# A change to a kernel

A Trainium2 kernel in Tile for eight cores. Each change is traced through the code before it is run; then its result is given, and at the end why.

## The inputs

From the reference program:

~~~python
D_MODEL = 1024
BATCH = 1
SEQ = 1024
DEPTH = 1
GRID_W = 64
CTX_LEN = 256
CHUNK = 128
Q_BLOCK = 128
EPS = 1e-6
ROPE_THETA = 10000.0
N_MOD = 6
A_HEADS = 4
A_HEAD_DIM = 64
A_WIDTH = A_HEADS * A_HEAD_DIM
ATT_Q_HEADS = 8
ATT_KV_HEADS = 2
ATT_HEAD_DIM = 64
ATT_REP = ATT_Q_HEADS // ATT_KV_HEADS
ATT_WIDTH = ATT_Q_HEADS * ATT_HEAD_DIM
ATT_KV_WIDTH = ATT_KV_HEADS * ATT_HEAD_DIM
ATT_SCALE = ATT_HEAD_DIM ** -0.5
ROPE_AXIS_DIM = ATT_HEAD_DIM // 2
ROPE_AXIS_FREQS = ROPE_AXIS_DIM // 2
C_WIDTH = 256
D_MIX = A_WIDTH + ATT_WIDTH + C_WIDTH
D_FF = 2816
OFF_AU = 0
OFF_AV = OFF_AU + A_WIDTH
OFF_Q = OFF_AV + A_WIDTH
OFF_K = OFF_Q + ATT_WIDTH
OFF_V = OFF_K + ATT_KV_WIDTH
OFF_CB = OFF_V + ATT_KV_WIDTH
OFF_CC = OFF_CB + C_WIDTH
OFF_CH = OFF_CC + C_WIDTH
D_IN = OFF_CH + C_WIDTH
kernel_name = "hybrid_parallel_heads_diffusion_trunk"
_first_inputs = setup_float32
~~~

The reference program's inputs, by name, type and shape, before any split over the cores:

~~~text
x: bfloat16 [1, 1024, 1024]
c: bfloat16 [1, 1024]
ctx: bfloat16 [1, 256, 1024]
c_ctx: bfloat16 [1024]
w_mod: bfloat16 [1, 1024, 6144]
b_mod: bfloat16 [1, 6144]
norm1_g: bfloat16 [1, 1024]
w_in: bfloat16 [1, 1024, 2048]
q_norm_g: bfloat16 [1, 64]
k_norm_g: bfloat16 [1, 64]
gmlp_w: bfloat16 [1, 4, 128, 128]
gmlp_b: bfloat16 [1, 4, 128]
conv_c_w: bfloat16 [1, 3, 256]
w_out: bfloat16 [1, 1024, 1024]
norm2_g: bfloat16 [1, 1024]
ffn_up: bfloat16 [1, 1024, 5632]
ffn_conv_w: bfloat16 [1, 3, 5632]
ffn_down: bfloat16 [1, 2816, 1024]
final_g: bfloat16 [1024]
~~~

## The kernel

This version passes the check below. Parts that the changes do not touch are left out, as marked.

~~~python
import numpy as np
import ml_dtypes
from contextlib import ExitStack
from concourse import mybir, bass
from concourse.libnrt import PhysicalAddress, get_dma_mask_from_physical, logical_to_physical_core_id
BF = mybir.dt.bfloat16
F32 = mybir.dt.float32
ALU = mybir.AluOpType
AF = mybir.ActivationFunctionType
AX = mybir.AxisListType
PSUM = bass.MemoryType.PSUM
G8 = [list(range(8))]
EPS = 1e-6
DEPTH = 3
def input_shard_spec():
    return {}
def _tables():
    t = np.arange(1024)
    row, col = (t // 64).astype(np.float64), (t % 64).astype(np.float64)
    inv = 10000.0 ** (-2.0 * np.arange(16) / 32.0)
    ang = np.stack([row[:, None] * inv, col[:, None] * inv], axis=1)
    c, s = np.cos(ang), np.sin(ang)
    cf = np.stack([c, c], axis=2).reshape(1024, 64)
    sf = np.stack([-s, s], axis=2).reshape(1024, 64)
    return np.concatenate([cf, sf], axis=1).astype(np.float32)
def _masks():
    m = np.zeros((8, 18), np.float32)
    for r in range(8):
        if r > 0:
            m[r, r - 1] = 1.0
            m[r, 16] = 1.0
        if r < 7:
            m[r, 8 + r + 1] = 1.0
            m[r, 17] = 1.0
    return m
def kernel(tc, ins, outs):
# ... lines 37 to 57 left out
    SYNC = mybir.DependencyInfo(mybir.DependencyClass.Sync, mybir.DependencyReason.DATA)
    def after(a, b):
        tc.add_manual_dep(a.ins, b.ins.name, SYNC, reason="order")
    es = ExitStack()
    with es:
        es.enter_context(tc.manual_schedule())
        wp = es.enter_context(tc.sbuf_pool(name="wp", bufs=1))
        cp = es.enter_context(tc.sbuf_pool(name="cp", bufs=1))
        er_cm = tc.sbuf_pool(name="er", bufs=1)
        er = er_cm.__enter__()
        ps1 = tc.tile_pool(name="ps1", bufs=1, space=PSUM)
        p1 = ps1.__enter__()
        win = wp.tile([128, 8, 2048], BF, name="win", offset=0)
        wm1 = wp.tile([128, 8, 256], BF, name="wm1", offset=32768)
        wm2 = wp.tile([128, 8, 512], BF, name="wm2", offset=36864)
        wout = wp.tile([128, 8, 1024], BF, name="wout", offset=45056)
        cx = [wp.tile([128, 1024], BF, name=f"cx{t}", offset=135168 + 2048 * t) for t in range(2)]
        cv = er.tile([128, 2, 8], BF, name="cv")
        xt = cp.tile([128, 1024], BF, name="xt")
        ident = cp.tile([128, 128], BF, name="ident")
        stream = []
        def wload(dst, src, hold=None):
            d = sp.dma_start(dst, src)
            if len(stream) >= DEPTH:
                after(d, stream[-DEPTH])
            if hold is not None:
                after(d, hold)
            stream.append(d)
# ... lines 86 to 89 left out
        r1 = er.tile([10, 128], BF, name="r1")
# ... lines 91 to 97 left out
        qg = cp.tile([128, 2, 64], BF, name="qg")
        pool.dma_start(qg[:, 0, :], ins["q_norm_g"][0:1, :].partition_broadcast(128))
        pool.dma_start(qg[:, 1, :], ins["k_norm_g"][0:1, :].partition_broadcast(128))
        rope = er.tile([128, 128], F32, name="rope")
        pool.dma_start(rope[:], rope_d[bass.ds(pid * 128, 128), :])
        mk = cp.tile([128, 18], F32, name="mk")
        pool.dma_start(mk[:], mask_d[bass.ds(pid, 1), :].partition_broadcast(128))
        r2 = er.tile([18, 128], BF, name="r2")
# ... lines 106 to 108 left out
        ones = cp.tile([128, 128], BF, name="ones")
        dve.memset(ones[:], 1.0)
        wz = cp.tile([128, 512], BF, name="wz")
        dve.memset(wz[:], 0.0)
        epsb = cp.tile([128, 1], F32, name="epsb")
        dve.memset(epsb[:], EPS)
        one = cp.tile([128, 1], F32, name="one")
        dve.memset(one[:], 1.0)
        wps = p1.tile([128, 512], F32, name="wps")
        def warm(n, dst=None):
            for _ in range(n):
                pe.matmul(wps[:] if dst is None else dst, lhsT=ones[:], rhs=wz[:], start=True, stop=True)
        def rsq(dst, src):
            act.activation(dst, src, AF.Ln, bias=epsb[0:src.shape[0], :])
            return act.activation(dst, dst, AF.Exp, scale=-0.5)
        th = er.tile([128, 2, 8], F32, name="th")
        dve.tensor_scalar(th[:], cv[:], -1.0, 80.0, ALU.mult, ALU.min)
        ssq = cp.tile([128, 4], F32, name="ssq")
        rs = cp.tile([128, 4], F32, name="rs")
        junk = cp.tile([128, 1024], BF, name="junk")
        sc = cp.tile([128, 2, 8], BF, name="sc")
# ... lines 130 to 138 left out
        r1t = cp.tile([128, 10], F32, name="r1t")
        g1n, bm1 = r1t[:, 0:8], r1t[:, 8:10]
        xn = wp.tile([128, 1024], BF, name="xn", offset=129536)
        cxn = [wp.tile([128, 1024], BF, name=f"cxn{t}", offset=139264 + 2048 * t) for t in range(2)]
        hT = er.tile([128, 8, 130], BF, name="hT")
        hcT = wp.tile([128, 8, 256], BF, name="hcT", offset=147456)
        xT = cp.tile([128, 8, 128], BF, name="xT")
        xnT = er.tile([128, 8, 128], BF, name="xnT")
        cxT = wp.tile([128, 8, 256], BF, name="cxT", offset=143360)
        def trans8(src, dsts, engs):
            for half in range(2):
                tp = p1.tile([128, 4, 128], BF, name="tp", tag="tp", bufs=4)
                for k in range(4):
                    kk = half * 4 + k
                    pe.transpose(tp[:, k, :], src[:, kk * 128:(kk + 1) * 128], ident[:])
                (act.copy if engs[half] else dve.tensor_copy)(dsts(half), tp[:])
        dve.tensor_scalar(cxn[0][:], cx[0][:], rs[:, 2:3], None, ALU.mult)
        xni = dve.tensor_scalar(xn[:], xt[:], rs[:, 0:1], None, ALU.mult)
        r1p = p1.tile([128, 10], BF, name="r1p", tag="tp", bufs=4)
        pe.transpose(r1p[:], r1[:], ident[0:10, 0:10])
        dve.tensor_copy(r1t[:], r1p[:])
        gm = p1.tile([128, 2, 2], F32, name="gm", tag="pj", bufs=3)
# ... lines 161 to 163 left out
        m1 = cp.tile([128, 2, 2], F32, name="m1")
        M1 = cp.tile([128, 8, 2, 2], F32, name="M1")
        m1i = dve.tensor_tensor(m1[:], gm[:], bm1.unsqueeze(2).to_broadcast([128, 2, 2]), ALU.add)
        with tc.collective(replica_groups=G8, shared_outs=[M1[:]], sems=1) as cc:
            inc = cc.remote_dma_broadcast_einops(M1[:], m1[:], remote_sem=cc.sems[0], repeat="R p t v -> S p R t v")
            cc.wait_inc(cc.sems[0], inc, acquire=[M1[:]])
        win_q = win[:, :, 512:1024]
        wload(cx[1][:], ctx_d[128:256, :], hold=m1i)
        for k in range(2):
            wload(win[:, k * 4:k * 4 + 4, 512:1024], win_v[:, k * 4:k * 4 + 4, 512:1024])
        r3 = er.tile([44, 3, 128], BF, name="r3")
        pool.dma_start(r3[:], f_cw.rearrange("w (t p) -> t w p", p=128))
        gw = er.tile([128, 4, 128], BF, name="gw")
        pool.dma_start(gw[:], ins["gmlp_w"][0].rearrange("h p q -> p h q"))
        rc = er.tile([128, 2, 2, 64], F32, name="rc")
        for i in (1, 0):
            s_ = 0.125 if i == 0 else 1.0
            dve.scalar_tensor_tensor(rc[:, i, 0, :], rope[:, 0:64], s_, qg[:, i, :], ALU.mult, ALU.mult)
            gsw = qg[:, i, :].rearrange("p (a h f) -> p a h f", a=2, h=2)
            osw = rc[:, i, 1, :].rearrange("p (a h f) -> p a h f", a=2, h=2)
            rsw = rope[:, 64:128].rearrange("p (a h f) -> p a h f", a=2, h=2)
            for hh in range(2):
                dve.scalar_tensor_tensor(osw[:, :, hh, :], rsw[:, :, hh, :], s_, gsw[:, :, 1 - hh, :], ALU.mult, ALU.mult)
        trans8(xn, lambda h: xnT[:, h * 4:h * 4 + 4, :], (0, 0))
        trans8(cxn[0], lambda h: cxT[:, h * 4:h * 4 + 4, 0:128], (1, 1))
        trans8(xt, lambda h: xT[:, h * 4:h * 4 + 4, :], (1, 0))
        warm(3)
        M1v = M1[:].rearrange("p r t v -> p (r t) v")
        A1 = cp.tile([128, 8, 2], F32, name="A1")
        dve.scalar_tensor_tensor(A1[:], M1v[:, 8:16, :], 1.0, g1n.unsqueeze(2).to_broadcast([128, 8, 2]), ALU.add, ALU.mult)
        def modul(dst, src, k, v, on_act):
            if on_act:
                act.activation(dst, src, AF.Identity, scale=A1[:, k, v:v + 1], bias=M1v[:, k, v:v + 1])
            else:
                dve.tensor_scalar(dst, src, A1[:, k, v:v + 1], M1v[:, k, v:v + 1], ALU.mult, ALU.add)
        for k in range(8):
            modul(hT[:, k, 1:129], xnT[:, k, :], k, 0, k % 3 == 1)
        act.activation(junk[:], cx[1][:], AF.Square, scale=1.0 / 32, accum_out=ssq[:, 3:4])
        kv = p1.tile([128, 256], F32, name="kv", tag="pj", bufs=3)
        for k in range(8):
            pe.matmul(kv[:], lhsT=hT[:, k, 1:129], rhs=win[:, k, 1024:1280], start=(k == 0), stop=(k == 7))
        kvs = cp.tile([128, 272], BF, name="kvs")
        KV = cp.tile([128, 8, 272], BF, name="KV")
        for e in range(2):
            pool.tensor_copy(kvs[:, 256 + 8 * e:264 + 8 * e], hT[:, :, 1 + 127 * e])
        def rope_pre(e, dst, src, b_, nh, i):
            av_ = dst.rearrange("p (h d) -> p h d", d=64)
            s3 = src.rearrange("p (h d) -> p h d", d=64)
            e.tensor_tensor(av_, s3, rc[:, i, 0, :].unsqueeze(1).to_broadcast([128, nh, 64]), ALU.mult)
            s5 = src.rearrange("p (h a t f) -> p h a t f", a=2, t=2, f=16)
            b5 = b_.rearrange("p (h a t f) -> p h a t f", a=2, t=2, f=16)
            r4 = rc[:, i, 1, :].rearrange("p (a t f) -> p a t f", a=2, t=2)
            for t in range(2):
                e.tensor_tensor(b5[:, :, :, t, :], s5[:, :, :, 1 - t, :],
                                r4[:, :, t, :].unsqueeze(1).to_broadcast([128, nh, 2, 16]), ALU.mult)
            return e.tensor_tensor(dst, dst, b_, ALU.add)
        s1 = er.tile([128, 16], F32, name="s1")
        kvf = er.tile([128, 256], F32, name="kvf")
        act.copy(kvf[:], kv[:])
        for g in range(2):
            act.activation(junk[:, g * 64:g * 64 + 64], kvf[:, g * 64:g * 64 + 64], AF.Square, scale=0.125, accum_out=s1[:, 12 + g:13 + g])
        pool.tensor_copy(kvs[:, 128:256], kvf[:, 128:256])
        kn = er.tile([128, 128], F32, name="kn")
        kr = er.tile([128, 128], BF, name="kr")
        rb = er.tile([128, 512], F32, name="rb")
        rope_pre(dve, kn[:], kvf[:, 0:128], rb[:, 0:128], 2, 1)
        rsq(s1[:, 12:14], s1[:, 12:14])
        rsq(rs[:, 3:4], ssq[:, 3:4])
        dve.tensor_tensor(kr[:].rearrange("p (h d) -> p h d", d=64), kn[:].rearrange("p (h d) -> p h d", d=64),
                          s1[:, 12:14].unsqueeze(2).to_broadcast([128, 2, 64]), ALU.mult)
        dve.tensor_scalar(cxn[1][:], cx[1][:], rs[:, 3:4], None, ALU.mult)
        warm(3)
        tk = p1.tile([128, 128], BF, name="tk", tag="tp", bufs=4)
        pe.transpose(tk[:], kr[:], ident[:])
        kvi = dve.tensor_copy(kvs[:, 0:128], tk[:])
        with tc.collective(replica_groups=G8, shared_outs=[KV[:]], sems=1) as cc:
            inc = cc.remote_dma_broadcast_einops(KV[:], kvs[:], remote_sem=cc.sems[0], repeat="R p f -> S p R f")
            cc.wait_inc(cc.sems[0], inc, acquire=[KV[:]])
        gbr = cp.tile([4, 128], BF, name="gbr")
        pool.dma_start(gbr[:], ins["gmlp_b"][0])
        selt = cp.tile([4, 2, 128], BF, name="selt")
        pool.dma_start(selt[:], sel_d[:, :, :])
        for c in (256, 0, 1280, 1536, 1792):
            wload(win[:, :, c:c + 256], win_v[:, :, c:c + 256], hold=kvi if c == 256 else None)
        wm2_v = w_mod[:, bass.ds(pid * 512 + 2048, 512)].rearrange("(p j) n -> p j n", p=128)
        for h in range(2):
            wload(wm2[:, h * 4:h * 4 + 4, :], wm2_v[:, h * 4:h * 4 + 4, :])
        wout_v = w_out.rearrange("(k p) n -> p k n", p=128)
        for h in range(4):
# ... lines 253 to 256 left out
        def load_up(i, hold=None):
            t = wp.tile([128, 8, 2, 256], BF, name=f"wup{i}", offset=45056 + 16384 + i * 8192)
            for a in range(2):
                wload(t[:, :, a, :], up_v[:, :, a, i * 256:(i + 1) * 256], hold=hold if a == 0 else None)
            wup.append(t)
        def load_dn(i):
            t = wp.tile([128, 2, 1024], BF, name=f"wdn{i}", offset=i * 4096)
            wload(t[:], dn_v[:, 2 * i:2 * i + 2, :])
            wdn.append(t)
        qf = er.tile([128, 512], F32, name="qf")
        qn = wp.tile([128, 512], F32, name="qn", offset=133120)
        qr = er.tile([128, 512], BF, name="qr")
        sq = er.tile([128, 512], F32, name="sq")
        trans8(cxn[1], lambda h: cxT[:, h * 4:h * 4 + 4, 128:256], (1, 1))
        qp = p1.tile([128, 512], F32, name="qp", tag="pj", bufs=3)
        for k in range(8):
            pe.matmul(qp[:].rearrange("p (j g d) -> p j g d", g=2, d=64), lhsT=hT[:, k, 1:129],
                      rhs=win_q[:, k, :].rearrange("p (g j d) -> p j g d", g=2, d=64), start=(k == 0), stop=(k == 7))
        for k in range(8):
            modul(hcT[:, k, :], cxT[:, k, :], k, 1, k in (1, 4))
        kvc = []
        for t in range(2):
            kvc.append(p1.tile([128, 256], F32, name=f"kvc{t}", tag="pj", bufs=3))
            for k in range(8):
                pe.matmul(kvc[t][:], lhsT=hcT[:, k, t * 128:(t + 1) * 128], rhs=win[:, k, 1024:1280], start=(k == 0), stop=(k == 7))
        for h in range(2):
            act.copy(qf[:, h * 256:h * 256 + 256], qp[:, h * 256:h * 256 + 256])
        act.activation(sq[:], qf[:], AF.Square, scale=0.125)
        kcf = er.tile([128, 2, 256], F32, name="kcf")
        for t in range(2):
            act.copy(kcf[:, t, :], kvc[t][:])
        rope_pre(pool, qn[:, 256:512], qf[:, 256:512], rb[:, 256:512], 4, 0)
        rope_pre(dve, qn[:, 0:256], qf[:, 0:256], rb[:, 0:256], 4, 0)
        QT = [cp.tile([128, 2, 128], BF, name=f"QT{i}") for i in range(2)]
        def q_norm(e, h):
            e.tensor_tensor(qr[:, h * 256:h * 256 + 256].rearrange("p (h d) -> p h d", d=64),
                            qn[:, h * 256:h * 256 + 256].rearrange("p (h d) -> p h d", d=64),
                            s1[:, h * 4:h * 4 + 4].unsqueeze(2).to_broadcast([128, 4, 64]), ALU.mult)
        def q_trans(h, tq):
            for j in range(2):
                pe.transpose(tq[:, j, :], qr[:, h * 256 + j * 128:h * 256 + j * 128 + 128], ident[:])
            dve.tensor_copy(QT[h][:], tq)
        KcT = cp.tile([128, 256], BF, name="KcT")
        Vc = cp.tile([128, 2, 128], BF, name="Vc")
        kcb = er.tile([128, 2, 2, 64], BF, name="kcb")
        mixT = cp.tile([128, 8, 128], BF, name="mixT")
        wsT = cp.tile([128, 4, 128], BF, name="wsT")
        tw = p1.tile([128, 4, 128], BF, name="tw", tag="tp", bufs=4)
        for h in range(4):
            pe.transpose(tw[:, h, :], gw[:, h, :], ident[:])
        r2p = p1.tile([128, 18], BF, name="r2p", tag="tp", bufs=4)
        pe.transpose(r2p[:], r2[:], ident[0:18, 0:18])
        r3p = p1.tile([128, 3, 44], BF, name="r3p", tag="tp", bufs=4)
        for w in range(3):
            pe.transpose(r3p[:, w, :], r3[:, w, :], ident[0:44, 0:44])
        sqc = er.tile([128, 2, 128], F32, name="sqc")
        act.activation(sqc[:], kcf[:, :, 0:128], AF.Square, scale=0.125)
        dve.tensor_reduce(s1[:, 8:12], sqc[:].rearrange("p t (h d) -> p (t h) d", d=64), AX.X, ALU.add)
        dve.tensor_reduce(s1[:, 0:8], sq[:].rearrange("p (h d) -> p h d", d=64), AX.X, ALU.add)
        rsq(s1[:, 0:12], s1[:, 0:12])
        q_norm(dve, 0)
        q_norm(pool, 1)
        q_trans(0, p1.tile([128, 2, 128], BF, name="tq", tag="tp", bufs=4)[:])
        for t in range(2):
            for g in range(2):
                dve.scalar_tensor_tensor(kcb[:, t, g, :], kcf[:, t, g * 64:g * 64 + 64], s1[:, 8 + 2 * t + g:9 + 2 * t + g],
                                         qg[:, 1, :], ALU.mult, ALU.mult)
        pool.tensor_copy(Vc[:], kcf[:, :, 128:256])
        tk2 = p1.tile([128, 2, 128], BF, name="tk2", tag="tp", bufs=4)
        for t in range(2):
            pe.transpose(tk2[:, t, :], kcb[:, t, :, :], ident[:])
        dve.tensor_copy(KcT[:], tk2[:].rearrange("p t n -> p (t n)"))
        r2t = cp.tile([128, 18], F32, name="r2t")
        act.copy(r2t[:], r2p[:])
        bm2, g2n = r2t[:, 0:4], r2t[:, 4:12]
        ccw = r2t[:, 12:18].rearrange("p (w t) -> p w t", w=3)
        fcwf = cp.tile([128, 3, 44], F32, name="fcwf")
        act.copy(fcwf[:], r3p[:])
        act.copy(wsT[:], tw[:])
        def halo(dst, src, tmp, red):
            for s in range(2):
                dve.tensor_tensor(tmp[:, s, :, :], src(s), mk[:, s * 8:(s + 1) * 8].unsqueeze(1).to_broadcast([128, 8, 8]), ALU.mult)
            dve.tensor_reduce(red, tmp, AX.X, ALU.add)
            dve.tensor_copy(dst[:, :, 0], red[:, 0, :])
            dve.tensor_copy(dst[:, :, 129], red[:, 1, :])
        ht_ = cp.tile([128, 2, 8, 8], F32, name="ht_")
        hr_ = cp.tile([128, 2, 8], F32, name="hr_")
        def projT(dsts, c0, n):
            for t in range(2):
                for k in range(8):
                    pe.matmul(dsts[t], lhsT=win[:, k, c0 + t * 128:c0 + (t + 1) * 128],
                              rhs=hT[:, k, 0:130] if n == 130 else hT[:, k, 1:129], start=(k == 0), stop=(k == 7))
        m2 = cp.tile([128, 4], F32, name="m2")
        M2 = cp.tile([128, 8, 4], F32, name="M2")
        M2v = M2[:].rearrange("p r t -> p (r t)")
        G1 = M2v[:, 0:8]
        B2 = M2v[:, 8:16]
        A2 = cp.tile([128, 8], F32, name="A2")
# ... lines 355 to 358 left out
        ps2 = tc.tile_pool(name="ps2", bufs=1, space=PSUM, reuse_waits="tile")
        p2 = ps2.__enter__()
        SS = [p2.tile([128, 1536], F32, name=f"S{i}", offset=6144 * i) for i in range(2)]
        TT = [p2.tile([128, 512], F32, name=f"T{i}", offset=12288 + 2048 * i) for i in range(2)]
        Sb = [SS[i][:, 0:1280] for i in range(2)]
        pt0 = TT[0][:, 0:256].bitcast(BF).rearrange("p (t n) -> p t n", n=128)
        pt1 = TT[1][:, 0:384].bitcast(BF).rearrange("p (t n) -> p t n", n=128)
        Oa = TT[0][:, 256:512].rearrange("p (j g d) -> p j g d", g=2, d=64)
        Oc = TT[1][:, 384:512].rearrange("p (g d) -> p g d", g=2)
        Op = [Oa[:, 0, :, :], Oa[:, 1, :, :], Oc, Oa[:, 0, :, :]]
        Pb = [wp.tile([128, 1280], BF, name=f"P{i}", offset=126976 + i * 2560) for i in range(2)]
        PTb = [wp.tile([128, 10, 128], BF, name=f"PT{i}", offset=135168 + i * 2560) for i in range(2)]
        sums = cp.tile([128, 8], F32, name="sums")
        nmx = cp.tile([128, 8], F32, name="nmx")
        rin = cp.tile([128, 8], F32, name="rin")
        Ob = cp.tile([128, 8, 64], BF, name="Ob")
        def scores(n):
            j, g = n // 2, n % 2
            pr = slice(g * 64, g * 64 + 64)
            S = Sb[n % 2]
            q_ = QT[j // 2][pr, j % 2, :]
            for r in range(2):
                pe.matmul(S[:, r * 512:(r + 1) * 512], lhsT=q_, rhs=KV[pr, r * 4:(r + 1) * 4, 0:128], start=True, stop=True)
            pe.matmul(S[:, 1024:1280], lhsT=q_, rhs=KcT[pr, :], start=True, stop=True)
        def rowmax(n):
            dve.tensor_reduce(nmx[:, n:n + 1], Sb[n % 2], AX.X, ALU.max, negate=True)
        def expo(n):
            act.activation(Pb[n % 2][:], Sb[n % 2], AF.Exp, bias=nmx[:, n:n + 1], accum_out=sums[:, n:n + 1])
        def transp(n):
            for t in range(10):
                pe.transpose(pt0[:, t, :] if t < 4 else pt1[:, t - 4, :], Pb[n % 2][:, t * 128:(t + 1) * 128], ident[:])
        def evac_a(n):
            act.copy(PTb[n % 2][:, 0:4, :], pt0)
        def evac_d(n):
            dve.tensor_copy(PTb[n % 2][:, 4:10, :], pt1)
        def pv(n):
            g = n % 2
            for t in range(10):
                rhs = KV[:, t, 128 + g * 64:192 + g * 64] if t < 8 else Vc[:, t - 8, g * 64:g * 64 + 64]
                pe.matmul(Op[n // 2][:, g, :], lhsT=PTb[n % 2][:, t, :], rhs=rhs, start=(t == 0), stop=(t == 9))
        Obv = Ob[:].rearrange("p (g j) d -> p j g d", g=2)
        def normo(j):
            dve.reciprocal(rin[:, 2 * j:2 * j + 2], sums[:, 2 * j:2 * j + 2])
            dve.tensor_tensor(Obv[:, j, :, :], Op[j], rin[:, 2 * j:2 * j + 2].unsqueeze(2).to_broadcast([128, 2, 64]), ALU.mult)
        mo = [None] * 8
        def mo_part(f, ks, first, last):
            for i, k in enumerate(ks):
                pe.matmul(mo[f][:, 0:128], lhsT=wout[:, k, f * 128:(f + 1) * 128], rhs=mixT[:, k, :],
                          start=(first and i == 0), stop=(last and i == len(ks) - 1))
        def o_trans(dst, hs):
            for i, t in enumerate(hs):
                pe.transpose(dst[:, i, :], Ob[:, 2 * t:2 * t + 2, :], ident[:])
        gx = er.tile([128, 512], F32, name="gx")
        gq = er.tile([128, 512], F32, name="gq")
        gg = er.tile([128, 512], F32, name="gg")
        ug = gg[:, 256:512].rearrange("p (t n) -> p t n", t=2)
        vg = gg[:, 0:256].rearrange("p (h d) -> p h d", d=64)
        mu = cp.tile([128, 4], F32, name="mu")
        var = cp.tile([128, 4], F32, name="var")
        vsq = cp.tile([128, 4, 64], F32, name="vsq")
        vln = cp.tile([128, 4, 64], BF, name="vln")
        zz = cp.tile([128, 2, 130], F32, name="zz")
        ccs = cp.tile([128, 2, 130], F32, name="ccs")
        cbs = cp.tile([128, 2, 128], F32, name="cbs")
        yy = cp.tile([128, 2, 128], F32, name="yy")
        y2 = vsq[:].rearrange("p h d -> p (h d)").rearrange("p (t n) -> p t n", t=2)
        def short_conv():
            for w in range(3):
                dst = yy[:] if w == 0 else y2
                pool.tensor_tensor(dst, zz[:, :, w:w + 128], ccw[:, w, :].unsqueeze(2).to_broadcast([128, 2, 128]), ALU.mult)
                if w:
                    pool.tensor_tensor(yy[:], yy[:], y2, ALU.add)
            pool.tensor_tensor(mixT[:, 6:8, :], cbs[:], yy[:], ALU.mult)
        scores(0)
        rowmax(0)
        scores(1)
        rowmax(1)
        expo(0)
        q_trans(1, SS[1][:, 1408:1536].bitcast(BF).rearrange("p (t n) -> p t n", t=2))
        avu = TT[0][:]
        for k in range(8):
            pe.matmul(avu[:, 0:256], lhsT=hT[:, k, 1:129], rhs=win[:, k, 256:512], start=(k == 0), stop=(k == 7))
        projT([avu[:, 256 + 128 * t:384 + 128 * t] for t in range(2)], 0, 128)
        pcb = TT[1][:, 0:256].rearrange("p (t n) -> p t n", t=2)
        projT([pcb[:, t, :] for t in range(2)], 1280, 128)
        act.copy(gx[:], avu)
        act.activation(gq[:], avu, AF.Square, scale=0.044715 ** 0.5)
        act.copy(cbs[:], pcb)
        halo(hT[:], lambda s: KV[:, :, 264 - 8 * s:272 - 8 * s].rearrange("p r k -> p k r"), ht_[:], hr_[:])
        dve.scalar_tensor_tensor(gq[:], gq[:], 1.0, gx[:], ALU.add, ALU.mult)
        dve.tensor_scalar(gq[:], gq[:], -1.5957691216057308, 43.0, ALU.mult, ALU.min)
        def spare(n, w, o=0):
            return SS[n % 2][:, 1280 + o:1280 + o + w]
        def proj1(dst, c0):
            for k in range(8):
                pe.matmul(dst, lhsT=win[:, k, c0:c0 + 128], rhs=hT[:, k, 0:130], start=(k == 0), stop=(k == 7))
        for n in range(8):
            if n + 2 < 8:
                scores(n + 2)
                if n < 4:
                    proj1(spare(n, 130), (1536, 1792)[n % 2] + 128 * (n // 2))
            if n == 2:
                gm2 = spare(0, 4, 132)
                for t in range(4):
                    for j in range(8):
                        pe.matmul(gm2[:, t:t + 1], lhsT=wm2[:, j, t * 128:(t + 1) * 128], rhs=sc[:, 0, j:j + 1], start=(j == 0), stop=(j == 7))
            if n > 0:
                pv(n - 1)
            transp(n)
# ... lines 468 to 470 left out
                rowmax(n + 2)
            evac_a(n)
            evac_d(n)
            if n in (0, 2):
                act.copy(ccs[:, n // 2, :], spare(n, 130))
            if n in (1, 3):
                dve.tensor_tensor(zz[:, n // 2, :], spare(n, 130), ccs[:, n // 2, :], ALU.mult)
            if n == 0:
                act.activation(gq[:], gq[:], AF.Exp)
            if n == 1:
                act.activation(gq[:], gq[:], AF.Ln, bias=one[:])
                act.activation(gq[:], gq[:], AF.Exp, scale=-1.0)
                pool.tensor_tensor(gg[:], gq[:], gx[:], ALU.mult)
            if n == 2:
                dve.tensor_tensor(m2[:], gm2, bm2, ALU.add)
                with tc.collective(replica_groups=G8, shared_outs=[M2[:]], sems=1) as cc:
                    inc = cc.remote_dma_broadcast_einops(M2[:], m2[:], remote_sem=cc.sems[0], repeat="R p t -> S p R t")
                    cc.wait_inc(cc.sems[0], inc, acquire=[M2[:]])
                dve.tensor_reduce(mu[:], vg, AX.X, ALU.add)
                dve.tensor_scalar(mu[:], mu[:], 1.0 / 64, None, ALU.mult)
                pool.tensor_tensor(vg, vg, mu[:].unsqueeze(2).to_broadcast([128, 4, 64]), ALU.subtract)
                pool.tensor_tensor(vsq[:], vg, vg, ALU.mult)
            if n == 3:
                normo(0)
                dve.tensor_reduce(var[:], vsq[:], AX.X, ALU.add)
                dve.tensor_scalar(var[:], var[:], 1.0 / 64, None, ALU.mult)
                rsq(var[:], var[:])
                pool.tensor_tensor(vln[:], vg, var[:].unsqueeze(2).to_broadcast([128, 4, 64]), ALU.mult)
                short_conv()
            if n == 5:
                normo(1)
            if n == 6:
                b2 = p2.tile([128, 512], F32, name="b2", offset=4096)
                to = b2[:, 0:128].bitcast(BF).rearrange("p (t n) -> p t n", t=2)
# ... lines 505 to 509 left out
                    pe.matmul(mx[:, t, :], lhsT=selt[:, t, :], rhs=gbr[:], start=False, stop=True)
                dve.tensor_copy(mixT[:, 2:5:2, :], to)
                dve.tensor_tensor(mixT[:, 0:2, :], mx, ug, ALU.mult)
                normo(2)
        for f in (0, 1, 3, 4, 5):
            mo[f] = p2.tile([128, 512], F32, name=f"mo{f}", offset=2048 * f)
            mo_part(f, (6, 7, 0, 1, 2, 4), True, False)
            if f == 1:
                pv(7)
        normo(3)
        mo[2] = p2.tile([128, 512], F32, name="mo2", offset=4096)
        to2 = TT[1][:, 0:128].bitcast(BF).rearrange("p (t n) -> p t n", t=2)
        o_trans(to2, (1, 3))
        mo_part(2, (6, 7, 0, 1, 2, 4), True, False)
        mo[6], mo[7] = mo[0], mo[1]
        dve.tensor_copy(mixT[:, 3:6:2, :], to2)
        dve.scalar_tensor_tensor(A2[:], M2v[:, 16:24], 1.0, g2n, ALU.add, ALU.mult)
        er_cm.__exit__(None, None, None)
        wk = es.enter_context(tc.sbuf_pool(name="wk", bufs=2, reuse_waits="tile"))
        lt = es.enter_context(tc.sbuf_pool(name="lt", bufs=1, reuse_waits="tile"))
        x1T = lt.tile([128, 8, 128], F32, name="x1T")
        x1b = lt.tile([128, 8, 128], BF, name="x1b")
        sq2 = junk[:].rearrange("p (f n) -> p f n", f=8)
        u2 = lt.tile([128, 8, 128], F32, name="u2")
        msq = TT[0][:, 0:128]
# ... lines 535 to 543 left out
        h2T = lt.tile([128, 8, 130], BF, name="h2T")
        hb = lt.tile([128, 2, 8], BF, name="hb")
        hf = lt.tile([128, 2, 8], F32, name="hf")
        HB = lt.tile([128, 8, 2, 8], BF, name="HB")
# ... lines 548 to 551 left out
        with tc.collective(replica_groups=G8, shared_outs=[HB[:]], sems=1) as cc:
            inc = cc.remote_dma_broadcast_einops(HB[:], hb[:], remote_sem=cc.sems[0], repeat="R p e k -> S p R e k")
            cc.wait_inc(cc.sems[0], inc, acquire=[HB[:]])
        for k in range(8):
            dve.scalar_tensor_tensor(u2[:, k, :], x1T[:, k, :], A2[:, k:k + 1], rr, ALU.mult, ALU.mult)
# ... lines 557 to 561 left out
        g2r = lt.tile([128, 8, 128], BF, name="g2r")
        pool.tensor_copy(g2r[:], M2v[:, 24:32].unsqueeze(2).to_broadcast([128, 8, 128]))
        fg = lt.tile([128, 1024], BF, name="fg")
# ... lines 565 to 567 left out
        ps4 = tc.tile_pool(name="ps4", bufs=1, space=PSUM, reuse_waits="tile")
        p4 = ps4.__enter__()
        us = [p4.tile([128, 130], F32, name=f"u{i}", offset=2048 * i) for i in range(6)]
        dn = [p4.tile([128, 512], F32, name=f"dn{i}", offset=12288 + 2048 * i) for i in range(2)]
        gts = [None] * 22
        YOn = [wp.tile([128, 1024], BF, name=f"YOn{r}", offset=45056 + 2048 * r) for r in range(1, 4)]
        YOb = [wp.tile([128, 4, 512], BF, name=f"YOb{i}", offset=45056 + 8192 + 4096 * i) for i in range(2)]
# ... lines 575 to 577 left out
        x1 = lt.tile([128, 1024], BF, name="x1")
        g2b = lt.tile([128, 1024], F32, name="g2b")
        def down(i):
            for n in range(2):
                pe.matmul(dn[n][:], lhsT=gts[i][:], rhs=wdn[i // 2][:, i % 2, n * 512:(n + 1) * 512], start=(i == 0), stop=(i == 21))
        def up(i, a, cols):
            wt = wup[i // 2]
            c0 = (i % 2) * 128
            for k in range(8):
                pe.matmul(us[(2 * i + a) % 6][:, cols], lhsT=wt[:, k, a, c0:c0 + 128], rhs=h2T[:, k, cols], start=(k == 0), stop=(k == 7))
        def conv(i, a):
            u_ = us[(2 * i + a) % 6]
            ti = a * 22 + i
            t1 = wk.tile([128, 128], F32, name="t1", tag=f"t1{a}", bufs=2)
            act.activation(t1[:], u_[:, 1:129], AF.Copy, scale=fcwf[:, 1, ti:ti + 1])
            t2 = wk.tile([128, 128], F32, name="t2", tag=f"t2{a}", bufs=2)
            dve.scalar_tensor_tensor(t2[:], u_[:, 0:128], fcwf[:, 0, ti:ti + 1], t1[:], ALU.mult, ALU.add)
            t3 = wk.tile([128, 128], F32, name="t3", tag=f"t3{a}", bufs=2)
            dve.scalar_tensor_tensor(t3[:], u_[:, 2:130], fcwf[:, 2, ti:ti + 1], t2[:], ALU.mult, ALU.add)
            return t3
        def fin(i, cvd):
            sg = wk.tile([128, 128], F32, name="sg", tag="sg", bufs=2)
            act.activation(sg[:], cvd[1][:], AF.Silu)
            gt = wk.tile([128, 128], BF, name="gt", tag="gt", bufs=5)
            pool.tensor_tensor(gt[:], sg[:], cvd[0][:], ALU.mult)
            gts[i] = gt
        def g2_half(half, bank):
            gp = dn[bank][:].rearrange("p (t n) -> p t n", n=128)
            for t in range(4):
                pe.matmul(gp[:, t, :], lhsT=g2r[:, half * 4 + t, :], rhs=ident[:], start=True, stop=True)
            act.copy(g2b[:, half * 512:(half + 1) * 512], dn[bank][:])
# ... lines 609 to 651 left out
        x2 = wp.tile([128, 1024], F32, name="x2", offset=61440)
        xg = wp.tile([128, 1024], F32, name="xg", offset=61440 + 4096)
        fs = cp.tile([128, 4], F32, name="fs")
# ... lines 655 to 659 left out
        fr = lt.tile([128, 1], F32, name="fr")
# ... lines 661 to 666 left out
        yo = wp.tile([128, 1024], BF, name="yo", offset=61440 + 8192)
# ... lines 668 to 672 left out
        with tc.collective(replica_groups=G8, shared_outs=[t[:] for t in YOn + YOb], sems=5) as cc:
            for arm in tc.SwitchCoreId([mybir.EngineType.Pool], n=256):
                rank = arm.logical % 8
                def phys(r):
                    return logical_to_physical_core_id(arm.logical - rank + r, arm.node_id_4, trn_type="TRN2")
# ... lines 678 to 680 left out
                if rank == 0:
                    cc.wait_entry_barrier(synchronizes=[t[:] for t in YOn + YOb])
                    n = [get_dma_mask_from_physical(phys(r), dst).bit_count() for r in range(8)]
                    for r in range(1, 4):
                        cc.wait_inc(cc.sems[r - 1], n[r], acquire=[YOn[r - 1][:]])
                    for i in range(2):
                        cc.wait_inc(cc.sems[3 + i], sum(n[4:]), acquire=[YOb[i][:]])
                elif rank < 4:
                    cc.remote_dma(YOn[rank - 1][:], yo[:], remote_sem=cc.sems[rank - 1], **to_root)
# ... lines 690 to 697 left out
~~~

## The check

Each version is built for the chip and then run in the instruction-level simulator with its race detector on. The run must end, and the outputs must be finite and agree with the reference within bounds. A version can fail by a data race, a semaphore race, a deadlock, NaN or inf, wrong values, a read of memory that it has not written, or a refusal by the build. The simulator fills memory that was never written with NaN and refuses most reads of bytes that still belong to an earlier tile. Tile gives a tile its slot at its first write; tiles of one tag take their slots in the order in which the code first writes them, while other ready work may be reordered; a deadlock over slots is found when the kernel is built.

## Change 1, to the kernel above

~~~diff
--- before.py
+++ after.py
@@ -186,7 +186,6 @@
                 dve.scalar_tensor_tensor(osw[:, :, hh, :], rsw[:, :, hh, :], s_, gsw[:, :, 1 - hh, :], ALU.mult, ALU.mult)
         trans8(xn, lambda h: xnT[:, h * 4:h * 4 + 4, :], (0, 0))
         trans8(cxn[0], lambda h: cxT[:, h * 4:h * 4 + 4, 0:128], (1, 1))
-        trans8(xt, lambda h: xT[:, h * 4:h * 4 + 4, :], (1, 0))
         warm(3)
         M1v = M1[:].rearrange("p r t v -> p (r t) v")
         A1 = cp.tile([128, 8, 2], F32, name="A1")
@@ -198,7 +197,6 @@
                 dve.tensor_scalar(dst, src, A1[:, k, v:v + 1], M1v[:, k, v:v + 1], ALU.mult, ALU.add)
         for k in range(8):
             modul(hT[:, k, 1:129], xnT[:, k, :], k, 0, k % 3 == 1)
-        act.activation(junk[:], cx[1][:], AF.Square, scale=1.0 / 32, accum_out=ssq[:, 3:4])
         kv = p1.tile([128, 256], F32, name="kv", tag="pj", bufs=3)
         for k in range(8):
             pe.matmul(kv[:], lhsT=hT[:, k, 1:129], rhs=win[:, k, 1024:1280], start=(k == 0), stop=(k == 7))
@@ -228,11 +226,12 @@
         rb = er.tile([128, 512], F32, name="rb")
         rope_pre(dve, kn[:], kvf[:, 0:128], rb[:, 0:128], 2, 1)
         rsq(s1[:, 12:14], s1[:, 12:14])
+        act.activation(junk[:], cx[1][:], AF.Square, scale=1.0 / 32, accum_out=ssq[:, 3:4])
         rsq(rs[:, 3:4], ssq[:, 3:4])
         dve.tensor_tensor(kr[:].rearrange("p (h d) -> p h d", d=64), kn[:].rearrange("p (h d) -> p h d", d=64),
                           s1[:, 12:14].unsqueeze(2).to_broadcast([128, 2, 64]), ALU.mult)
         dve.tensor_scalar(cxn[1][:], cx[1][:], rs[:, 3:4], None, ALU.mult)
-        warm(3)
+        trans8(xt, lambda h: xT[:, h * 4:h * 4 + 4, :], (0, 0))
         tk = p1.tile([128, 128], BF, name="tk", tag="tp", bufs=4)
         pe.transpose(tk[:], kr[:], ident[:])
         kvi = dve.tensor_copy(kvs[:, 0:128], tk[:])
@@ -263,6 +262,14 @@
             t = wp.tile([128, 2, 1024], BF, name=f"wdn{i}", offset=i * 4096)
             wload(t[:], dn_v[:, 2 * i:2 * i + 2, :])
             wdn.append(t)
+        def halo(dst, src, tmp, red):
+            for s in range(2):
+                dve.tensor_tensor(tmp[:, s, :, :], src(s), mk[:, s * 8:(s + 1) * 8].unsqueeze(1).to_broadcast([128, 8, 8]), ALU.mult)
+            dve.tensor_reduce(red, tmp, AX.X, ALU.add)
+            dve.tensor_copy(dst[:, :, 0], red[:, 0, :])
+            dve.tensor_copy(dst[:, :, 129], red[:, 1, :])
+        ht_ = cp.tile([128, 2, 8, 8], F32, name="ht_")
+        hr_ = cp.tile([128, 2, 8], F32, name="hr_")
         qf = er.tile([128, 512], F32, name="qf")
         qn = wp.tile([128, 512], F32, name="qn", offset=133120)
         qr = er.tile([128, 512], BF, name="qr")
@@ -292,10 +299,11 @@
             e.tensor_tensor(qr[:, h * 256:h * 256 + 256].rearrange("p (h d) -> p h d", d=64),
                             qn[:, h * 256:h * 256 + 256].rearrange("p (h d) -> p h d", d=64),
                             s1[:, h * 4:h * 4 + 4].unsqueeze(2).to_broadcast([128, 4, 64]), ALU.mult)
-        def q_trans(h, tq):
+        def q_trans(h):
+            tq = p1.tile([128, 2, 128], BF, name="tq", tag="tp", bufs=4)
             for j in range(2):
                 pe.transpose(tq[:, j, :], qr[:, h * 256 + j * 128:h * 256 + j * 128 + 128], ident[:])
-            dve.tensor_copy(QT[h][:], tq)
+            return tq
         KcT = cp.tile([128, 256], BF, name="KcT")
         Vc = cp.tile([128, 2, 128], BF, name="Vc")
         kcb = er.tile([128, 2, 2, 64], BF, name="kcb")
@@ -304,19 +312,35 @@
         tw = p1.tile([128, 4, 128], BF, name="tw", tag="tp", bufs=4)
         for h in range(4):
             pe.transpose(tw[:, h, :], gw[:, h, :], ident[:])
-        r2p = p1.tile([128, 18], BF, name="r2p", tag="tp", bufs=4)
-        pe.transpose(r2p[:], r2[:], ident[0:18, 0:18])
-        r3p = p1.tile([128, 3, 44], BF, name="r3p", tag="tp", bufs=4)
+        rp = p1.tile([128, 150], BF, name="rp", tag="tp", bufs=4)
+        r2p, r3p = rp[:, 0:18], rp[:, 18:150].rearrange("p (w t) -> p w t", w=3)
+        pe.transpose(r2p, r2[:], ident[0:18, 0:18])
         for w in range(3):
             pe.transpose(r3p[:, w, :], r3[:, w, :], ident[0:44, 0:44])
+        def projT(dsts, c0, n):
+            for t in range(2):
+                for k in range(8):
+                    pe.matmul(dsts[t], lhsT=win[:, k, c0 + t * 128:c0 + (t + 1) * 128],
+                              rhs=hT[:, k, 0:130] if n == 130 else hT[:, k, 1:129], start=(k == 0), stop=(k == 7))
+        gx = er.tile([128, 512], F32, name="gx")
+        gq = er.tile([128, 512], F32, name="gq")
+        gg = er.tile([128, 512], F32, name="gg")
+        avu = p1.tile([128, 512], F32, name="avu", tag="pj", bufs=3)
+        for k in range(8):
+            pe.matmul(avu[:, 0:256], lhsT=hT[:, k, 1:129], rhs=win[:, k, 256:512], start=(k == 0), stop=(k == 7))
+        projT([avu[:, 256 + 128 * t:384 + 128 * t] for t in range(2)], 0, 128)
         sqc = er.tile([128, 2, 128], F32, name="sqc")
         act.activation(sqc[:], kcf[:, :, 0:128], AF.Square, scale=0.125)
         dve.tensor_reduce(s1[:, 8:12], sqc[:].rearrange("p t (h d) -> p (t h) d", d=64), AX.X, ALU.add)
         dve.tensor_reduce(s1[:, 0:8], sq[:].rearrange("p (h d) -> p h d", d=64), AX.X, ALU.add)
         rsq(s1[:, 0:12], s1[:, 0:12])
+        act.copy(gx[:], avu[:])
+        act.activation(gq[:], avu[:], AF.Square, scale=0.044715 ** 0.5)
+        halo(hT[:], lambda s: KV[:, :, 264 - 8 * s:272 - 8 * s].rearrange("p r k -> p k r"), ht_[:], hr_[:])
         q_norm(dve, 0)
         q_norm(pool, 1)
-        q_trans(0, p1.tile([128, 2, 128], BF, name="tq", tag="tp", bufs=4)[:])
+        dve.tensor_copy(QT[0][:], q_trans(0)[:])
+        tq1 = q_trans(1)
         for t in range(2):
             for g in range(2):
                 dve.scalar_tensor_tensor(kcb[:, t, g, :], kcf[:, t, g * 64:g * 64 + 64], s1[:, 8 + 2 * t + g:9 + 2 * t + g],
@@ -326,26 +350,20 @@
         for t in range(2):
             pe.transpose(tk2[:, t, :], kcb[:, t, :, :], ident[:])
         dve.tensor_copy(KcT[:], tk2[:].rearrange("p t n -> p (t n)"))
+        dve.tensor_copy(QT[1][:], tq1[:])
+        dve.scalar_tensor_tensor(gq[:], gq[:], 1.0, gx[:], ALU.add, ALU.mult)
+        dve.tensor_scalar(gq[:], gq[:], -1.5957691216057308, 43.0, ALU.mult, ALU.min)
+        act.activation(gq[:], gq[:], AF.Exp)
+        act.activation(gq[:], gq[:], AF.Ln, bias=one[:])
+        act.activation(gq[:], gq[:], AF.Exp, scale=-1.0)
+        pool.tensor_tensor(gg[:], gq[:], gx[:], ALU.mult)
         r2t = cp.tile([128, 18], F32, name="r2t")
-        act.copy(r2t[:], r2p[:])
+        act.copy(r2t[:], r2p)
         bm2, g2n = r2t[:, 0:4], r2t[:, 4:12]
         ccw = r2t[:, 12:18].rearrange("p (w t) -> p w t", w=3)
         fcwf = cp.tile([128, 3, 44], F32, name="fcwf")
-        act.copy(fcwf[:], r3p[:])
+        act.copy(fcwf[:], r3p)
         act.copy(wsT[:], tw[:])
-        def halo(dst, src, tmp, red):
-            for s in range(2):
-                dve.tensor_tensor(tmp[:, s, :, :], src(s), mk[:, s * 8:(s + 1) * 8].unsqueeze(1).to_broadcast([128, 8, 8]), ALU.mult)
-            dve.tensor_reduce(red, tmp, AX.X, ALU.add)
-            dve.tensor_copy(dst[:, :, 0], red[:, 0, :])
-            dve.tensor_copy(dst[:, :, 129], red[:, 1, :])
-        ht_ = cp.tile([128, 2, 8, 8], F32, name="ht_")
-        hr_ = cp.tile([128, 2, 8], F32, name="hr_")
-        def projT(dsts, c0, n):
-            for t in range(2):
-                for k in range(8):
-                    pe.matmul(dsts[t], lhsT=win[:, k, c0 + t * 128:c0 + (t + 1) * 128],
-                              rhs=hT[:, k, 0:130] if n == 130 else hT[:, k, 1:129], start=(k == 0), stop=(k == 7))
         m2 = cp.tile([128, 4], F32, name="m2")
         M2 = cp.tile([128, 8, 4], F32, name="M2")
         M2v = M2[:].rearrange("p r t -> p (r t)")
@@ -364,8 +382,7 @@
         pt0 = TT[0][:, 0:256].bitcast(BF).rearrange("p (t n) -> p t n", n=128)
         pt1 = TT[1][:, 0:384].bitcast(BF).rearrange("p (t n) -> p t n", n=128)
         Oa = TT[0][:, 256:512].rearrange("p (j g d) -> p j g d", g=2, d=64)
-        Oc = TT[1][:, 384:512].rearrange("p (g d) -> p g d", g=2)
-        Op = [Oa[:, 0, :, :], Oa[:, 1, :, :], Oc, Oa[:, 0, :, :]]
+        Op = [Oa[:, j % 2, :, :] for j in range(4)]
         Pb = [wp.tile([128, 1280], BF, name=f"P{i}", offset=126976 + i * 2560) for i in range(2)]
         PTb = [wp.tile([128, 10, 128], BF, name=f"PT{i}", offset=135168 + i * 2560) for i in range(2)]
         sums = cp.tile([128, 8], F32, name="sums")
@@ -398,8 +415,8 @@
                 pe.matmul(Op[n // 2][:, g, :], lhsT=PTb[n % 2][:, t, :], rhs=rhs, start=(t == 0), stop=(t == 9))
         Obv = Ob[:].rearrange("p (g j) d -> p j g d", g=2)
         def normo(j):
-            dve.reciprocal(rin[:, 2 * j:2 * j + 2], sums[:, 2 * j:2 * j + 2])
-            dve.tensor_tensor(Obv[:, j, :, :], Op[j], rin[:, 2 * j:2 * j + 2].unsqueeze(2).to_broadcast([128, 2, 64]), ALU.mult)
+            dve.reciprocal(rin[:, 2 * j:2 * j + 4], sums[:, 2 * j:2 * j + 4])
+            dve.tensor_tensor(Obv[:, j:j + 2, :, :], Oa, rin[:, 2 * j:2 * j + 4].rearrange("p (j g) -> p j g", g=2).unsqueeze(3).to_broadcast([128, 2, 2, 64]), ALU.mult)
         mo = [None] * 8
         def mo_part(f, ks, first, last):
             for i, k in enumerate(ks):
@@ -408,9 +425,6 @@
         def o_trans(dst, hs):
             for i, t in enumerate(hs):
                 pe.transpose(dst[:, i, :], Ob[:, 2 * t:2 * t + 2, :], ident[:])
-        gx = er.tile([128, 512], F32, name="gx")
-        gq = er.tile([128, 512], F32, name="gq")
-        gg = er.tile([128, 512], F32, name="gg")
         ug = gg[:, 256:512].rearrange("p (t n) -> p t n", t=2)
         vg = gg[:, 0:256].rearrange("p (h d) -> p h d", d=64)
         mu = cp.tile([128, 4], F32, name="mu")
@@ -434,34 +448,27 @@
         scores(1)
         rowmax(1)
         expo(0)
-        q_trans(1, SS[1][:, 1408:1536].bitcast(BF).rearrange("p (t n) -> p t n", t=2))
-        avu = TT[0][:]
-        for k in range(8):
-            pe.matmul(avu[:, 0:256], lhsT=hT[:, k, 1:129], rhs=win[:, k, 256:512], start=(k == 0), stop=(k == 7))
-        projT([avu[:, 256 + 128 * t:384 + 128 * t] for t in range(2)], 0, 128)
+        pcc = TT[0][:, 0:260].rearrange("p (t n) -> p t n", t=2)
+        pch = [TT[0][:, 260:390], TT[1][:, 256:386]]
         pcb = TT[1][:, 0:256].rearrange("p (t n) -> p t n", t=2)
+        gm2 = TT[1][:, 388:392]
         projT([pcb[:, t, :] for t in range(2)], 1280, 128)
-        act.copy(gx[:], avu)
-        act.activation(gq[:], avu, AF.Square, scale=0.044715 ** 0.5)
+        projT([pcc[:, t, :] for t in range(2)], 1536, 130)
+        projT(pch, 1792, 130)
+        for t in range(4):
+            for j in range(8):
+                pe.matmul(gm2[:, t:t + 1], lhsT=wm2[:, j, t * 128:(t + 1) * 128], rhs=sc[:, 0, j:j + 1], start=(j == 0), stop=(j == 7))
         act.copy(cbs[:], pcb)
-        halo(hT[:], lambda s: KV[:, :, 264 - 8 * s:272 - 8 * s].rearrange("p r k -> p k r"), ht_[:], hr_[:])
-        dve.scalar_tensor_tensor(gq[:], gq[:], 1.0, gx[:], ALU.add, ALU.mult)
-        dve.tensor_scalar(gq[:], gq[:], -1.5957691216057308, 43.0, ALU.mult, ALU.min)
-        def spare(n, w, o=0):
-            return SS[n % 2][:, 1280 + o:1280 + o + w]
-        def proj1(dst, c0):
-            for k in range(8):
-                pe.matmul(dst, lhsT=win[:, k, c0:c0 + 128], rhs=hT[:, k, 0:130], start=(k == 0), stop=(k == 7))
+        act.copy(ccs[:], pcc)
+        for t in range(2):
+            dve.tensor_tensor(zz[:, t, :], pch[t], ccs[:, t, :], ALU.mult)
+        dve.tensor_tensor(m2[:], gm2, bm2, ALU.add)
+        with tc.collective(replica_groups=G8, shared_outs=[M2[:]], sems=1) as cc:
+            inc = cc.remote_dma_broadcast_einops(M2[:], m2[:], remote_sem=cc.sems[0], repeat="R p t -> S p R t")
+            cc.wait_inc(cc.sems[0], inc, acquire=[M2[:]])
         for n in range(8):
             if n + 2 < 8:
                 scores(n + 2)
-                if n < 4:
-                    proj1(spare(n, 130), (1536, 1792)[n % 2] + 128 * (n // 2))
-            if n == 2:
-                gm2 = spare(0, 4, 132)
-                for t in range(4):
-                    for j in range(8):
-                        pe.matmul(gm2[:, t:t + 1], lhsT=wm2[:, j, t * 128:(t + 1) * 128], rhs=sc[:, 0, j:j + 1], start=(j == 0), stop=(j == 7))
             if n > 0:
                 pv(n - 1)
             transp(n)
@@ -471,34 +478,19 @@
                 rowmax(n + 2)
             evac_a(n)
             evac_d(n)
-            if n in (0, 2):
-                act.copy(ccs[:, n // 2, :], spare(n, 130))
-            if n in (1, 3):
-                dve.tensor_tensor(zz[:, n // 2, :], spare(n, 130), ccs[:, n // 2, :], ALU.mult)
-            if n == 0:
-                act.activation(gq[:], gq[:], AF.Exp)
             if n == 1:
-                act.activation(gq[:], gq[:], AF.Ln, bias=one[:])
-                act.activation(gq[:], gq[:], AF.Exp, scale=-1.0)
-                pool.tensor_tensor(gg[:], gq[:], gx[:], ALU.mult)
-            if n == 2:
-                dve.tensor_tensor(m2[:], gm2, bm2, ALU.add)
-                with tc.collective(replica_groups=G8, shared_outs=[M2[:]], sems=1) as cc:
-                    inc = cc.remote_dma_broadcast_einops(M2[:], m2[:], remote_sem=cc.sems[0], repeat="R p t -> S p R t")
-                    cc.wait_inc(cc.sems[0], inc, acquire=[M2[:]])
                 dve.tensor_reduce(mu[:], vg, AX.X, ALU.add)
                 dve.tensor_scalar(mu[:], mu[:], 1.0 / 64, None, ALU.mult)
                 pool.tensor_tensor(vg, vg, mu[:].unsqueeze(2).to_broadcast([128, 4, 64]), ALU.subtract)
                 pool.tensor_tensor(vsq[:], vg, vg, ALU.mult)
             if n == 3:
-                normo(0)
                 dve.tensor_reduce(var[:], vsq[:], AX.X, ALU.add)
                 dve.tensor_scalar(var[:], var[:], 1.0 / 64, None, ALU.mult)
                 rsq(var[:], var[:])
                 pool.tensor_tensor(vln[:], vg, var[:].unsqueeze(2).to_broadcast([128, 4, 64]), ALU.mult)
                 short_conv()
-            if n == 5:
-                normo(1)
+            if n == 4:
+                normo(0)
             if n == 6:
                 b2 = p2.tile([128, 512], F32, name="b2", offset=4096)
                 to = b2[:, 0:128].bitcast(BF).rearrange("p (t n) -> p t n", t=2)
@@ -510,13 +502,12 @@
                     pe.matmul(mx[:, t, :], lhsT=selt[:, t, :], rhs=gbr[:], start=False, stop=True)
                 dve.tensor_copy(mixT[:, 2:5:2, :], to)
                 dve.tensor_tensor(mixT[:, 0:2, :], mx, ug, ALU.mult)
-                normo(2)
         for f in (0, 1, 3, 4, 5):
             mo[f] = p2.tile([128, 512], F32, name=f"mo{f}", offset=2048 * f)
             mo_part(f, (6, 7, 0, 1, 2, 4), True, False)
             if f == 1:
                 pv(7)
-        normo(3)
+        normo(2)
         mo[2] = p2.tile([128, 512], F32, name="mo2", offset=4096)
         to2 = TT[1][:, 0:128].bitcast(BF).rearrange("p (t n) -> p t n", t=2)
         o_trans(to2, (1, 3))
~~~

### Trace

1. The diff, hunk by hunk.
 - `trans8(xt, ...)` moves from before the A1 modulation to just before `tk`, with engines (0,0). It takes two tiles of tag `tp`.
 - The Square of `cx[1]` into `junk` and `ssq[:, 3:4]` moves after `rsq(s1[:, 12:14])`.
 - The second `warm(3)` goes (`wps` writes only).
 - `halo`, `ht_`, `hr_`, `projT`, `gx`, `gq`, `gg` are defined earlier.
 - `q_trans` now allocates and returns a `tp` tile; `r2p` and `r3p` become views of one `tp` tile `rp`.
 - `avu` becomes a `pj` tile of p1, and its projection and GELU move before the attention.
 - `halo(hT)` and `QT[1]` move earlier.
 - `Oc` in TT[1] goes: `Op[j]` is `Oa[:, j % 2]` in TT[0], and `normo` covers two j at once.
 - The 130-wide c-branch projections and `gm2` move from spare columns of SS to TT[0]/TT[1] before the loop, with the M2 collective.
 - `normo` runs at n == 4 and after `pv(7)`; the mean moves to n == 1.

2. The moved Square. Does anything read `ssq[:, 3:4]` before its write? The only printed reader is `rsq(rs[:, 3:4], ssq[:, 3:4])`, the next line. `junk[:, 0:128]` was written by the two k-norm Squares, and nothing reads it as data. `cx[1]` is loaded by the `wload` held on `m1i`, earlier in the text. The write stands directly in front of its reader.

3. The xt transposes. The `tp` tiles run: r1p, xn (2), cxn0 (2), xt (2), tk, cxn1 (2). Each is copied out before a fifth is needed. Both xt copies are now on VectorE, ahead of the `tk` copy, and wait only on PE transposes issued before `tk`. `xT` is not read in the printed part before this point. No cycle here.

4. `rp`. Are the transposes legal at these addresses? The Trainium skill's PSUM page says a 2-byte transpose writes slots two at a time as one 4-byte word, so runs must be even and start on 4 bytes. `r2p` is 18 elements at byte 0; `r3p` starts at element 18, byte 36, and its rows are 44 elements, at bytes 36, 124 and 212. All starts are multiples of 4 and all lengths even. 150 × 2 = 300 bytes fit one bank, and the views are 18 + 3·44 = 150 wide. Each element lands where it belongs.

5. Slots of `tp` after that: tw, rp, tq(0), tq1, tk2, with four slots. `tw` and `rp` are read late by `act.copy(r2t[:], r2p)`, `act.copy(fcwf[:], r3p)` and `act.copy(wsT[:], tw[:])`. Can tk2 get a slot?
 - Before tk2's first write, `dve.tensor_copy(QT[0][:], q_trans(0)[:])` has been issued, so tq(0)'s slot is freed. Live tiles are tw, rp and tq1; tk2 is the fourth.
 - If tk2 were instead forced onto tw's slot by rotation, it would wait for `wsT` on ScalarE, behind `act.activation(gq[:], gq[:], AF.Exp)`. That waits for VectorE's gq operations, behind the `KcT` copy, which waits for tk2: a cycle.
 - Slots come from a free pool, so tq(0)'s slot is available. With r2p and r3p still separate, tq1 would have held the last slot and the cycle would be real; the merge removes it. This depends on the free-pool allocation.

6. Slots of `pj`, three: gm, kv, qp, then kvc0 on gm's, kvc1 on kv's, avu on qp's. `gm` is read by `m1i`, `kv` by `act.copy(kvf[:], kv[:])`, `qp` by the two `act.copy(qf...)`. All stand before the taking write and depend on nothing later. Banks: wps 1 + tp 4 + pj 3 = 8. The avu groups (0:256, 256:384, 384:512) run one after the other, so a clearing `start` never meets an open group. `win` columns 256 and 0 are the first two loads of the `for c in (256, 0, ...)` loop, above.

7. `halo` early. It reads KV after `cc.wait_inc(... acquire=[KV[:]])`, `mk` loaded early, and writes hT columns 0 and 129. avu reads only 1:129. The first 130-wide reads are `projT([pcc...], 1536, 130)`, later. The KV broadcast needs only `kvs`, finished with `kvi`, so VectorE waiting here blocks no peer's send.

8. GELU. `gx` and `gq` are written from `avu[:]` by ScalarE; VectorE forms the two gq steps, then Exp, Ln, Exp, then Pool writes `gg` from SBUF operands only. All names exist before use; `one` is set near the top. `vg` is centred at n == 1 and squared, and `var` is reduced at n == 3 before `short_conv` reuses `vsq` as `y2`.

9. ps2 takes over p1's banks under `reuse_waits="tile"`. `scores(0)` may wait for ScalarE's late copies. Those wait for VectorE work whose PE producers all precede `scores(0)`, so no loop closes. Lines 355 to 358, which end p1, are left out.

10. The pre-loop projections. pcc is TT[0] 0:260, pch[0] TT[0] 260:390, pcb TT[1] 0:256, pch[1] TT[1] 256:386, gm2 TT[1] 388:392: disjoint and inside 512. Groups run singly; the 130-wide ones start at bytes 0, 520, 1040 and 1024. Does ScalarE read a bank while VectorE or PE uses it? `cbs` and `ccs` are read after the PE groups; VectorE's `zz` needs `ccs`, and `cbs` is earlier on ScalarE's FIFO. Tile also serializes same-bank accesses of two engines within a tensor. `transp(0)` and `pv(0)` overwrite 0:256 and 256:512 only after those readers. Each VectorE operation has one PSUM input.

11. M2 early: `bm2` comes from r2t, copied before; `sc` and `wm2` are filled earlier. M2 is a cp tile with bufs=1 of its own, so remote arrivals hit no reused bytes. Every rank sends before it needs the result.

12. The attention outputs by hand.
 - At n = 1, pv(0) writes Oa[0] g0; n = 2, pv(1) Oa[0] g1; n = 3, pv(2) Oa[1] g0; n = 4, pv(3) Oa[1] g1, then `normo(0)` reads all of Oa and sums 0:4.
 - At n = 5, pv(4) overwrites Oa[0], after `normo(0)` in the text and so ordered by a tracked write-after-read. pv(5) and pv(6) follow; pv(7) runs after mo[1], then `normo(2)` uses sums 4:8.
 - `transp(n)` clears the bank's bits, but each pv chain of ten is complete before it. ScalarE's `evac_a` and VectorE's `normo` both read TT[0]; the same-tensor bank tracking separates them.

13. Shapes in `normo`: out `Obv[:, j:j + 2]` and Oa are both [128,2,2,64]. rin column 2j+g matches sums column n = 2j+g, broadcast over d. Three free dims, as `rope_pre` already gives a tensor_tensor through its broadcast `r4`. Columns 0:2 of j are ready by n == 6 for mixT 2 and 4 (heads 0,1 and 4,5); j = 2,3 are ready for `o_trans(to2, (1, 3))`. Lines 505 to 509 are left out.

14. Removed names `spare` and `proj1` have no printed reader left; lines 468 to 470 are left out. SBUF tiles are the same set in another order, so no sum changes.

15. Weighing: no certain fault was found. The riskiest new access is tk2's slot, closed by `dve.tensor_copy(QT[0][:], q_trans(0)[:])` standing before it. The next is pv(4) over Oa, closed by `normo(0)` at n == 4. The forecast is that the version passes; if it fails, a slot cycle is the likeliest form.

Verdict before the run: it passes the check (chance of passing: 84 in 100).

### Result

The version passed the check.

## Why change 1 passed

A near version deadlocked:

~~~text
concourse.bass_interp.DeadlockException: Deadlock detected!
Tile tk2_473 (needed by I-474, InstMatmult from kernel.py::351) is waiting for a slot of tag 'tp' of pool 'ps1' (bufs=4); all of that tag's slots are held by r2p_412, r3p_414, tq_465, tw_407.
Tile wdn0_496 (needed by I-497, InstDMACopy from kernel.py::80) is waiting for a slot of tag 'offset=0 bytes=4096 bufs=1 align_bytes=32' of pool 'wp' (bufs=1); live tiles on the bytes of that tag's free slots: win_115.
If the tiles on a line above must be live at the same time, raise bufs= for their tag or give some of them another tag.
[cut]
~~~

From that version to this one:

~~~diff
--- before.py
+++ after.py
@@ -313,7 +313,7 @@
         for h in range(4):
             pe.transpose(tw[:, h, :], gw[:, h, :], ident[:])
-        r2p = p1.tile([128, 18], BF, name="r2p", tag="tp", bufs=4)
-        pe.transpose(r2p[:], r2[:], ident[0:18, 0:18])
-        r3p = p1.tile([128, 3, 44], BF, name="r3p", tag="tp", bufs=4)
+        rp = p1.tile([128, 150], BF, name="rp", tag="tp", bufs=4)
+        r2p, r3p = rp[:, 0:18], rp[:, 18:150].rearrange("p (w t) -> p w t", w=3)
+        pe.transpose(r2p, r2[:], ident[0:18, 0:18])
         for w in range(3):
             pe.transpose(r3p[:, w, :], r3[:, w, :], ident[0:44, 0:44])
@@ -359,9 +359,9 @@
         pool.tensor_tensor(gg[:], gq[:], gx[:], ALU.mult)
         r2t = cp.tile([128, 18], F32, name="r2t")
-        act.copy(r2t[:], r2p[:])
+        act.copy(r2t[:], r2p)
         bm2, g2n = r2t[:, 0:4], r2t[:, 4:12]
         ccw = r2t[:, 12:18].rearrange("p (w t) -> p w t", w=3)
         fcwf = cp.tile([128, 3, 44], F32, name="fcwf")
-        act.copy(fcwf[:], r3p[:])
+        act.copy(fcwf[:], r3p)
         act.copy(wsT[:], tw[:])
         m2 = cp.tile([128, 4], F32, name="m2")
~~~

The place most easily broken is tag `tp`, with four slots. At `tk2`'s first write, `tw`, `rp` and `tq1` are still live, and `tk2` is the fourth. The slot of the first `tq` is free again because `dve.tensor_copy(QT[0][:], q_trans(0)[:])` stands earlier.

The near version kept `r2p` and `r3p` as two tiles. Its message lists `r2p_412, r3p_414, tq_465, tw_407` as holding all four slots while `tk2_473` waits. `tq_465` is likely the second `tq`, since the other three leave only one slot for both.

No holder could be released. In the order of the code, the copy out of `tq1` follows the `KcT` copy on VectorE, and that copy needs `tk2`. The ScalarE copies out of `r2p`, `r3p` and `tw` follow `act.activation(gq[:], gq[:], AF.Exp)`, which needs two VectorE steps also behind the `KcT` copy.

`rp = p1.tile([128, 150], BF, ...)` turns two holders into one. The slot limit and holders come from the message, the order from the code. The `wdn0_496` line, waiting on `win_115`, is likely a consequence.

The merge is also sound for 2-byte transposes under the Trainium skill's PSUM page: runs of 18 and 44 elements start at bytes 0, 36, 124 and 212, all even lengths on 4-byte boundaries.

On a chip. No chip run of this version is shown, and a pass in the simulator leaves that open.

The trace in hindsight. The forecast was right. Step 5 decided it: it counted `tw`, `rp`, `tq1`, `tk2` and named the cycle that separate `r2p` and `r3p` would cause. Its open doubt, "This depends on the free-pool allocation", is settled for the build by the pass.

Step 10 is false in "`transp(0)` and `pv(0)` overwrite 0:256 and 256:512". `transp(0)` writes TT[0] 0:256 and TT[1] 0:384, and `pv(0)` writes only TT[0] 256:320. The ordering conclusion is unaffected.

Step 11 rests on left-out lines for filling `sc`, step 9 for the end of p1, and step 13 for the first output transposes.

To carry over. When evacuations of PSUM tiles move behind work that needs a later tile of the same tag, count the tiles still live at that tile's first write against `bufs`. If all slots are held, follow each holder's releasing copy along its engine's order to see whether it waits on that tile.
